# A change to a kernel

A Trainium2 kernel in raw Bass. Each change is traced through the code before it is run; then its result is given, and at the end why.

## The inputs

From the reference program:

~~~python
D_MODEL = 1024
BATCH = 1
SEQ = 512
DEPTH = 2
N_HEADS = D_MODEL // 128
HEAD_DIM = 64
ATTN_W = N_HEADS * 2 * HEAD_DIM
CONV_CH = D_MODEL
CONV_K = 31
D_FF = ((8 * D_MODEL // 3 + 255) // 256) * 256
NUM_BUCKETS = 32
MAX_DISTANCE = 128
Q_BLOCK = 128
N_BRANCH = 2
MIX_IN = 3 * ATTN_W + 2 * CONV_CH + N_BRANCH * D_MODEL
N_MOD = 9
EPS = 1e-6
kernel_name = "hybrid_diffattn_conformer_conv_macaron_adaln"
_drawn_inputs = setup_inputs
def setup_inputs(seed: int = 0) -> dict:
    key = jax.random.key(seed)
    ks = jax.random.split(key, 32)
    def nrm(k, shape, scale):
        return jax.random.normal(k, shape, jnp.float32) * scale
    def gain(k, shape):
        return 1.0 + 0.05 * jax.random.normal(k, shape, jnp.float32)
    L, D = DEPTH, D_MODEL
    return {
        "x": nrm(ks[0], (BATCH, SEQ, D), 1.0),
        "c": nrm(ks[1], (BATCH, D), 1.0),
        "ffn1_norm": gain(ks[2], (L, D)),
        "ffn1_w_in": nrm(ks[3], (L, D, 2 * D_FF), D ** -0.5),
        "ffn1_w_out": nrm(ks[4], (L, D_FF, D), D_FF ** -0.5),
        "mix_norm": gain(ks[5], (L, D)),
        "w_mix_in": nrm(ks[6], (L, D, MIX_IN), D ** -0.5),
        "lambda_q1": nrm(ks[7], (L, HEAD_DIM), 0.1),
        "lambda_k1": nrm(ks[8], (L, HEAD_DIM), 0.1),
        "lambda_q2": nrm(ks[9], (L, HEAD_DIM), 0.1),
        "lambda_k2": nrm(ks[10], (L, HEAD_DIM), 0.1),
        "subln_gain": gain(ks[11], (L, 2 * HEAD_DIM)),
        "w_attn_branch": nrm(ks[12], (L, ATTN_W, D), ATTN_W ** -0.5),
        "conv_dw": nrm(ks[13], (L, CONV_K, CONV_CH), CONV_K ** -0.5),
        "conv_dw_bias": nrm(ks[14], (L, CONV_CH), 0.02),
        "conv_ln_gain": gain(ks[15], (L, CONV_CH)),
        "conv_ln_bias": nrm(ks[16], (L, CONV_CH), 0.02),
        "w_conv_branch": nrm(ks[17], (L, CONV_CH, D), CONV_CH ** -0.5),
        "w_mix_out": nrm(ks[18], (L, D, D), D ** -0.5),
        "ffn2_norm": gain(ks[19], (L, D)),
        "ffn2_w_in": nrm(ks[20], (L, D, 2 * D_FF), D ** -0.5),
        "ffn2_w_out": nrm(ks[21], (L, D_FF, D), D_FF ** -0.5),
        "ada_w": nrm(ks[22], (L, D, N_MOD * D), 0.5 * D ** -0.5),
        "ada_b": nrm(ks[23], (L, N_MOD * D), 0.02),
        "rel_bias": nrm(ks[24], (N_HEADS, NUM_BUCKETS), 0.5),
        "final_norm": gain(ks[25], (D,)),
    }
def setup_inputs(seed=0):
    import zlib
    import numpy as np
    out = dict(_drawn_inputs(seed))
    spreads = {}
    factors = {'ffn1_norm': 5.051,
     'mix_norm': 4.316,
     'lambda_q1': 5.259,
     'lambda_k1': 59.56,
     'lambda_q2': 8.0,
     'lambda_k2': 8.0,
     'subln_gain': 6.356,
     'conv_dw_bias': 8.0,
     'conv_ln_gain': 6.245,
     'conv_ln_bias': 28.801,
     'ffn2_norm': 5.474}
    for name, (base, spread) in spreads.items():
        noise = np.random.default_rng([zlib.crc32(name.encode()), seed]).standard_normal(out[name].shape)
        drawn = base * np.exp(spread * noise) if base else spread * noise
        out[name] = __import__('jax').numpy.asarray(drawn.astype(out[name].dtype))
    for name, factor in factors.items():
        out[name] = (out[name] * factor).astype(out[name].dtype)
    return out
~~~

## The kernel

This version passes the check below. Parts that the changes do not touch are left out, as marked.

~~~python
import math
from contextlib import ExitStack
import numpy as np
import concourse.bass as bass
from concourse import mybir
from concourse.bass import ds
F32 = mybir.dt.float32
F32R = mybir.dt.float32r
ACT = mybir.ActivationFunctionType
AX = mybir.AxisListType
ALU = mybir.AluOpType
P = 128
D = 1024
TOK = 512
DEPTH = 2
HEADS = D // 128
HD = 64
CK = 31
PADL = CK - 1
FF = ((8 * D // 3 + 255) // 256) * 256
# ... lines 21 to 24 left out
KT = D // P
FT = FF // P
QB = TOK // P
# ... lines 28 to 37 left out
PH_PAIRS = dict(ffn1_in=FT, ffn1_out=12, mix=3 * HEADS, gb=KT // 2, ab=KT // 2, brb=KT // 2, mo=KT // 2, ffn2_in=FT, ffn2_out=12)
PH_USES = dict(ffn1_in=FT, ffn1_out=KT // 2, mix=3 * HEADS, gb=KT // 2, ab=KT // 2, brb=KT // 2, mo=KT // 2, ffn2_in=FT, ffn2_out=KT // 2)
def starts(sizes):
    out, at = {}, 0
# ... lines 42 to 45 left out
PAIR0, PAIRS = starts(PH_PAIRS)
USE0, USES = starts(PH_USES)
AUXN = 3 + 2
AUX_NORM = (0, 1, AUXN - 1)
# ... lines 50 to 53 left out
UNITS = 3 * KT + KT
UNIT_NORM = (0, KT, UNITS - KT)
UNIT_LN = 2 * KT
# ... lines 57 to 81 left out
def build(nc, a, onehot, out):
    ctx = ExitStack()
    names = {}
    def sem(name):
        if name not in names:
            names[name] = ctx.enter_context(nc.semaphore(name))
        return names[name]
    place = [(nc.sbuf_base + 31) // 32 * 32]
    def at(name, shape, dt, offset=None):
        size = int(np.prod(shape[1:])) * 4
        if offset is None:
            offset = place[0]
            place[0] += (size + 31) // 32 * 32
        assert offset + size <= nc.sbuf_usable_end - 64, name
        return nc.alloc_sbuf_tensor_at(name, shape, dt, offset=offset)
    KB = 1024
    X = at("x_res", [P, KT, TOK], F32)
    h0 = place[0]
    HHI = at("h_hi", [P, KT, TOK], F32R)
    HLO = at("h_lo", [P, KT, TOK], F32R)
    r0 = place[0]
    place[0] += 96 * KB
    raw = [at(f"w_raw{s}", [P, 8, P], F32) for s in range(2)]
    whi = [at(f"w_hi{s}", [P, 8, P], F32R) for s in range(2)]
    wlo = [at(f"w_lo{s}", [P, 8, P], F32R) for s in range(2)]
    SQ = at("squares", [P, TOK], F32)
    SSUM = at("running_sum", [P, TOK], F32)
    RSTD = at("rstd", [P, TOK], F32)
    t0 = place[0]
    T = [at(f"scaled{i}", [P, TOK], F32) for i in range(2)]
    JUNK = [at(f"row_junk{i}", [P, D], F32, t0 + i * 4 * KB) for i in range(2)]
    F = [at(f"full{i}", [P, TOK], F32) for i in range(2)]
# ... lines 114 to 118 left out
    OT = at("o_t", [P, TOK], F32)
# ... lines 120 to 129 left out
    AC = at("norm_scale", [P, 3, KT], F32)
    GC = at("gates", [P, 3, KT], F32)
    row_sq = at("row_squares", [P, QB], F32)
    row_var = at("row_variance", [P, QB], F32)
# ... lines 134 to 139 stand in the diff
    root_warm = at("root_warm", [P, 1], F32)
    minus_half = at("minus_half", [P, 1], F32)
    osum = at("o_square_sum", [P, QB], F32)
    ovar = at("o_variance", [P, QB], F32)
# ... lines 144 to 152 left out
    SHI = at("s_hi", [P, FT, TOK], F32R, r0)
    SLO = at("s_lo", [P, FT, TOK], F32R, r0 + FT * TOK * 4)
# ... lines 155 to 165 left out
    KLO = at("k_lo", [P, TOK], F32R, raw_at + 2 * KB)
    VT = at("v_t", [P, TOK], F32, ph + 4 * KB)
    V = at("v", [P, QB, P], F32, ph + 6 * KB)
    WT = at("weights_t", [P, QB, TOK], F32, ph + 8 * KB)
    GB = at("gate_b", [P, KT, TOK], F32, ph)
    CLO = at("conv_lo", [P, KT, TOK], F32R, ph + 16 * KB)
    PR = [[at(f"probs{par}_{m}", [P, (3 + par) * P], F32, ph + 16 * KB + par * 3 * KB + m * (3 + par) * 512)
           for m in range(2)] for par in range(2)]
    z0 = ph + 23 * KB
    Z = at("glu", [P, TOK + 32], F32, z0)
# ... lines 176 to 181 stand in the diff
    PV = [at(f"param_rows{l}", [P, P], F32, s0 + 512 * l) for l in range(DEPTH)]
    PV2 = at("param_rows2", [P, P], F32, s0 + 1024)
    OH = at("onehot_sb", [P, TOK + P], F32, s0 + 1536)
    TBR = at("table_rows", [P, BUCKETS], F32, s0 + 4096)
# ... lines 186 to 188 left out
    ACC0 = at("ada_acc_first", [P, 2 * D], F32, raw_at)
    BR = at("bias_row", [P, TOK + P], F32, s0 + 12448)
    CWR = at("tap_rows", [P, DEPTH, D], F32, h0)
    YO = at("y_rows", [P, QB, D], F32, h0)
    yroot = at("y_root", [P, QB], F32)
    yrstd = at("y_rstd", [P, QB], F32)
    bank = [ctx.enter_context(nc.psum_tensor(f"bank{i}", [P, TOK], F32)) for i in range(8)]
    G = bank[0:2]
    S = bank[2:4]
    TP = bank[4:6]
    O = bank[6]
    AUX = bank[7]
# ... lines 201 to 209 left out
    w_in = [a["ffn1_w_in"].rearrange("l (k p) f -> p (l k) f", p=P), a["ffn2_w_in"].rearrange("l (k p) f -> p (l k) f", p=P)]
# ... lines 211 to 215 left out
    w_ada = a["ada_w"].rearrange("l (k p) f -> p (l k) f", p=P)
# ... lines 217 to 224 left out
    w_raw = [sem(f"w_raw_in{s}") for s in range(2)]
    w_hi = [sem(f"w_hi_done{s}") for s in range(2)]
    w_lo = [sem(f"w_lo_done{s}") for s in range(2)]
    w_used = [sem(f"w_used{s}") for s in range(2)]
    acc_read = [sem(f"acc_read{b}") for b in range(2)]
    @block.sync
    def _(sp):
        def slab(pair, slot, src, n=8):
            sp.wait_ge(w_lo[slot], pair)
            sp.dma_start(raw[slot][:, 0:n, :], src).then_inc(w_raw[slot], 16)
        def cols(w, k0, n, c0):
            return w[:, ds(k0, n), ds(c0, P)]
        for k in range(KT):
            sp.dma_start(ADA0[:, k, D:2 * D], w_ada[:, k, D:2 * D]).then_inc(sem(f"ada0_scale{k}"), 16)
        for t in range(QB):
# ... lines 240 to 251 stand in the diff
                with sp.Fori(0, KT // 2) as i:
                    for m in range(6):
                        p = pair + PAIR0[f"ffn{w + 1}_out"] + i * 3 + m // 2
                        slab(p, m % 2, cols(w_out[w], l * FT + sum(OUTG[:m % 3]), OUTG[m % 3], i * (2 * P) + (m // 3) * P), OUTG[m % 3])
                if w == 1:
                    continue
                with sp.Fori(0, HEADS) as h:
                    for m in range(6):
                        slab(pair + PAIR0["mix"] + h * 3 + m // 2, m % 2, cols(w_mix, l * KT, 8, h * P + m * D))
                for name, wt, c0 in (("gb", w_mix, 6 * D), ("ab", w_ab, 0), ("brb", w_cb, 0), ("mo", w_mo, 0)):
                    with sp.Fori(0, KT // 2) as i:
                        for t in range(2):
                            slab(pair + PAIR0[name] + i, t, cols(wt, l * KT, 8, i * (2 * P) + t * P + c0))
        for n, t in enumerate((2, 0, 3, 1)):
            sp.wait_ge(sem("y_last"), n + 1)
            sp.wait_ge(sem(("y_scaled_act", "y_scaled_dve")[n % 2]), n // 2 + 1)
            sp.dma_start(out[0, t * P:(t + 1) * P, :], YO[:, t, :]).then_inc(sem("y_out"), 16)
        sp.wait_ge(sem("y_out"), 16 * QB)
    @block.gpsimd
    def _(pool):
        pool.memset(ident[:, :], 0.0).then_inc(sem("ident0"), 1)
        pool.memset(invd[:, :], 1.0 / D).then_inc(sem("consts"), 1)
# ... lines 274 to 280 left out
                pool.dma_start(PV[l][r:r + n, :], src).then_inc(sem("rows_in"), 16)
        pool.wait_ge(w_raw[1], 16)
        for l in range(DEPTH):
# ... lines 284 to 293 stand in the diff
                    pool.wait_ge(sem("acc_parts"), seq)
                else:
                    pool.wait_ge(sem("ada_step"), seq * KT + (k - 3))
                pool.dma_start(ada_raw[k % 4][:, :], w_ada[:, ds(layer * KT + k, 1), ds(m * D, D)].rearrange("p o f -> p (o f)"))\
                    .then_inc(sem(f"ada_in{k % 4}"), 16)
        pool.wait_ge(sem("ada0_step"), 2 * KT)
# ... lines 300 to 306 left out
        pool.wait_ge(sem("mod_summed"), 1)
        for l in range(DEPTH):
# ... lines 309 to 316 left out
            if l + 1 < DEPTH:
                with pool.Fori(0, CHUNKS_IN[1]) as g:
# ... lines 319 to 321 left out
            pool.wait_ge(sem(f"ada_in{i}"), (DEPTH * NMOD - CHUNKS_IN[1]) * (KT // 4) * 16)
    @block.scalar
    def _(act):
# ... lines 325 to 333 stand in the diff
            act.wait_ge(sem("aux_ready"), aux + 1)
            act.wait_ge(sem("unit_t"), unit)
            act.activation(RSTD[:, :], AUX[:, :], ACT.Sqrt, bias=eps[:, 0:1], scale=scale).then_inc(sem("aux_read"), 1)
        def unit_split(u, b, first, hi, func, scale, bias):
            act.wait_ge(sem("unit_t"), u + 1)
            act.wait_ge(sem("unit_lo"), u if first else u - 1)
            act.activation(F[b][:, :], T[b][:, :], func, bias=bias, scale=scale).then_inc(sem("unit_f"), 1)
            act.activation(hi, T[b][:, :], func, bias=bias, scale=scale).then_inc(sem("unit_hi"), 1)
        def unit_hi(u, b, hi, bias=0.0):
            act.wait_ge(sem("unit_t"), u + 1)
            act.activation(hi, T[b][:, :], ACT.Identity, bias=bias).then_inc(sem("unit_hi"), 1)
        def norm_units(l, k, pair):
            first = l == 0 and k == 0
            if first:
                act.wait_ge(sem("modc_ready"), 1)
            else:
                root(l * AUXN + AUX_NORM[k], l * UNITS + UNIT_NORM[k])
# ... lines 351 to 356 stand in the diff
                    w_hi_part(pair + 1, ENTRY_SPLITS[j])
        def plain_hi(n, j):
            act.wait_ge(sem("ac_ready"), n + 1)
            act.activation(tile(HHI2, j), tile(X2, j), ACT.Copy, scale=AC[:, n % 3, ds(j, 1)]).then_inc(sem("plain_hi"), 1)
        def out_gain(j):
            if j >= 2:
                act.wait_ge(sem("yt_ready"), j - 1)
            act.activation(T[j % 2][:, :], X[:, j, :], ACT.Copy, scale=PT2[:, j:j + 1]).then_inc(sem("y_gained"), 1)
        def out_copy(j):
            act.wait_ge(sem("yt_ready"), j + 1)
            act.activation(YO[:, :, j * P:(j + 1) * P], TP[j % 2][:, :].rearrange("p (t c) -> p t c", c=P), ACT.Copy)\
                .then_inc(sem("y_copied"), 1)
        def square_x(bank_use, t, n8, j):
            act.wait_ge(acc_read[t], bank_use + 1)
            act.wait_ge(sem("ssum_add"), n8 + j)
            act.activation(SQ[:, :], tile(X2, j), ACT.Square).then_inc(sem("sq_ready"), 1)
# ... lines 373 to 382 left out
        act.activation(BR[:, 0:TOK], TP[1][:, :], ACT.Copy).then_inc(sem("br_copied"), 1)
        act.activation(BR[:, TOK:TOK + P], TP[0][:, 0:P], ACT.Copy).then_inc(sem("br_copied"), 1)
# ... lines 385 to 393 left out
        w_hi_part(0, 0)
# ... lines 395 to 397 left out
        w_hi_part(0, 1)
        for j in range(1, KT):
            if j == 4:
                act.wait_ge(sem("x_back"), QB)
            plain_hi(0, j)
        for t in range(QB):
# ... lines 404 to 419 stand in the diff
            act.dma_start(BT[:, :], src).then_inc(sem("bt_in"), 16)
        for l in range(DEPTH):
# ... lines 422 to 432 stand in the diff
                    if split:
                        w_hi_part(p + 1, 0)
                    act.wait_ge(acc_read[0], u)
                    act.activation(T[0][:, :], gate[:, :], ACT.Tanh, scale=0.5).then_inc(sem("g_tanh"), 1)
# ... lines 437 to 444 stand in the diff
                    act.dma_start(BD[HEADS, :].rearrange("(p x) -> p x", p=P), BD[0, :].rearrange("(p x) -> p x", p=P))\
                        .then_inc(sem("br_again"), 16)
                    load_bias_tile(0)
# ... lines 448 to 478 left out
                def weights(i, hh):
# ... lines 480 to 490 left out
                def head_scale(hh):
                    act.wait_ge(sem("o_rstd"), hh + 1)
                    for t in range(QB):
                        act.activation(OT[:, t * P:(t + 1) * P], O[:, t * P:(t + 1) * P], ACT.Copy,
                                       scale=orstd[:, t:t + 1]).then_inc(sem("o_scaled"), 1)
# ... lines 496 to 498 left out
                def mix(h, first):
# ... lines 500 to 502 left out
                    def exps(i):
                        par, si, n = i % 2, hh * 4 + (QB - 1 - i), (i + 1) * P
                        for m in range(2):
                            act.wait_ge(sem("max_done"), si * 2 + (m + 1))
                            act.activation(PR[par][m][:, 0:n], PR[par][m][:, 0:n], ACT.Exp, bias=nmx[:, par, m:m + 1],
                                           scale=-1.0, accum_out=rsum[:, par, m:m + 1]).then_inc(sem("exp_done"), 1)
                    def first_map(i):
                        par, si, n = i % 2, hh * 4 + (QB - 1 - i), (i + 1) * P
                        act.wait_ge(sem("inv_ready"), si + 1)
                        act.activation(PR[par][0][:, 0:n], PR[par][0][:, 0:n], ACT.Copy,
                                       scale=rinv[:, par, 0:1]).then_inc(sem("first_scaled"), 1)
# ... lines 514 to 584 left out
                        act.activation(F[1][:, :], AUX[:, :], ACT.Copy).then_inc(sem("aux_read"), 1)
                    conv_norm(j, 1)
                with act.Fori(0, KT // 2) as i:
                    for t in range(2):
                        w_hi_part(l * PAIRS + PAIR0["brb"] + i + 1, t)
                        act.wait_ge(sem("merged"), l * KT + i * 2 + (t + 1))
                        act.activation(tile(MHI2, i * 2 + t), F[t][:, :], ACT.Copy).then_inc(sem("m_hi"), 1)
                with act.Fori(0, KT // 2) as i:
                    for t in range(2):
                        square_x(l * USES + USE0["mo"] + i, t, (l * 3 + 1) * KT, i * 2 + t)
                        w_hi_part(l * PAIRS + PAIR0["mo"] + i + 1, t)
                        plain_hi(l * 3 + 2, i * 2 + t)
        act.wait_ge(sem("y_means"), 1)
        act.activation(yroot[:, :], AUX[:, 0:QB], ACT.Sqrt, bias=eps[:, 0:1]).then_inc(sem("y_root"), 1)
        act.wait_ge(sem("y_rstd"), 1)
        for t in (2, 3):
            act.activation(YO[:, t, 0:D - P], YO[:, t, 0:D - P], ACT.Copy, scale=yrstd[:, t:t + 1]).then_inc(sem("y_scaled_act"), 1)
        act.wait_ge(sem("bt_in"), 16 * (DEPTH * HEADS + 1))
    @block.vector
    def _(dve):
        def w_lo_part(pair, slot, n=8):
# ... lines 606 to 615 stand in the diff
            dve.wait_ge(sem("ssum_clear"), count)
        def reciprocal(aux, r):
            dve.wait_ge(sem("aux_read"), aux + 1)
            dve.reciprocal(RSTD[:, :], RSTD[:, :]).then_inc(sem("rstd_ready"), 1)
            dve.wait_ge(sem("rstd_ready"), r)
        def unit_scale(u, b, first, src):
            dve.wait_ge(sem("unit_hi"), u if first else u - 1)
            dve.tensor_tensor(T[b][:, :], src, RSTD[:, :], ALU.mult).then_inc(sem("unit_t"), 1)
        def unit_gain(u, b, first, src, gain):
            dve.wait_ge(sem("unit_lo"), u if first else u - 1)
            dve.scalar_tensor_tensor(out=T[b][:, :], in0=src, scalar=gain, in1=RSTD[:, :],
                                     op0=ALU.mult, op1=ALU.mult).then_inc(sem("unit_t"), 1)
        def unit_lo(u, b, lo, hi, shift=None):
# ... lines 629 to 634 left out
            ins.then_inc(sem("unit_lo"), 1)
        def unit_rest(u, b, lo, hi):
            dve.wait_ge(sem("unit_hi"), u + 1)
            dve.tensor_tensor(lo, F[b][:, :], hi.bitcast(F32), ALU.subtract).then_inc(sem("unit_lo"), 1)
        def norm_scaled(l, k, j):
            unit_gain(l * UNITS + UNIT_NORM[k] + j, j % 2, j == 0, X[:, j, :], AC[:, k, j:j + 1])
        def norm_begin(l, k):
            if l == 0 and k == 0:
                dve.wait_ge(sem("aux_read"), 1)
            else:
                reciprocal(l * AUXN + AUX_NORM[k], l * RSN + RS_NORM[k])
            norm_scaled(l, k, 0)
            norm_scaled(l, k, 1)
        def norm_units(l, k, pair, rows):
            first = l == 0 and k == 0
            u = l * UNITS + UNIT_NORM[k]
            def scaled(j):
                norm_scaled(l, k, j)
            def low(j):
# ... lines 654 to 676 stand in the diff
                read_bank(1)
                scaled(4)
                w_lo_part(pair + 1, 1)
            scaled(5)
            low(4)
            scaled(6)
            low(5)
            scaled(7)
            low(6)
            low(7)
# ... lines 687 to 692 stand in the diff
            dve.tensor_copy(SHP[:, k, :, 0], sh).then_inc(sem("shift_parts"), 1)
            dve.wait_ge(sem("shift_parts"), 2 * n + 1)
            dve.tensor_tensor(SHP[:, k, :, 1], sh, SHP[:, k, :, 0].bitcast(F32), ALU.subtract).then_inc(sem("shift_parts"), 1)
        def plain_lo(n, j):
            dve.wait_ge(sem("plain_hi"), n * KT + j + 1)
            dve.scalar_tensor_tensor(out=tile(HLO2, j), in0=tile(X2, j), scalar=AC[:, n % 3, ds(j, 1)],
                                     in1=tile(HHI2, j).bitcast(F32), op0=ALU.mult, op1=ALU.subtract).then_inc(sem("plain_lo"), 1)
        def update_x(pair, slot, bank_use, t, k, j):
            dve.wait_ge(w_used[slot], pair + 1)
            dve.scalar_tensor_tensor(out=tile(X2, j), in0=G[t][:, :], scalar=GC[:, k, ds(j, 1)], in1=tile(X2, j),
                                     op0=ALU.mult, op1=ALU.add).then_inc(acc_read[t], 1)
        def add_square(n8, j):
            dve.wait_ge(sem("sq_ready"), n8 + j + 1)
            dve.wait_ge(sem("ssum_add"), n8 + j)
            dve.tensor_tensor(SSUM[:, :], SSUM[:, :], SQ[:, :], ALU.add).then_inc(sem("ssum_add"), 1)
# ... lines 708 to 722 left out
            dve.wait_ge(sem("mod_summed"), seq + 1)
# ... lines 724 to 726 left out
            dve.wait_ge(sem("ada0_step"), (n + 1) * KT)
# ... lines 728 to 739 left out
            dve.wait_ge(sem("mod_summed"), turn + 1)
# ... lines 741 to 769 left out
        def first_step(part, name, k):
            acc, cut = ACC0[:, part * D:(part + 1) * D], slice(part * D, (part + 1) * D)
            dve.wait_ge(sem(f"ada0_{name}{k}"), 16)
            if k == 0:
                dve.tensor_scalar(acc, ADA0[:, 0, cut], CA[:, 0:1], None, ALU.mult).then_inc(sem("ada0_step"), 1)
                return
            dve.wait_ge(sem("ada0_step"), (1 - part) * KT + k)
            dve.scalar_tensor_tensor(out=acc, in0=ADA0[:, k, cut], scalar=CA[:, k:k + 1], in1=acc,
                                     op0=ALU.mult, op1=ALU.add).then_inc(sem("ada0_step"), 1)
# ... lines 779 to 794 left out
        quarter_columns(KT).then_inc(sem("scale0_ready"), 1)
        dve.wait_ge(sem("scale0_ready"), 1)
# ... lines 797 to 810 left out
        dve.wait_ge(sem("mod_summed"), 1)
# ... lines 812 to 814 left out
        for l in range(DEPTH):
            for w in range(2):
                n_in, n_out = f"ffn{w + 1}_in", f"ffn{w + 1}_out"
                norm_units(l, 2 * w, l * PAIRS + PAIR0[n_in], (1.0, 1.0))
                if l == 0 and w == 0:
                    dve.wait_ge(sem("lambda_in"), 16 * 4 * DEPTH)
                    for m in range(DEPTH):
                        for n in range(2):
# ... lines 823 to 840 stand in the diff
                    if split:
                        w_lo_part(p + 1, 0)
                    dve.wait_ge(sem("g_tanh"), (l * 2 + w) * FT + i + 1)
                    dve.wait_ge(acc_read[1], u)
                    dve.scalar_tensor_tensor(out=T[1][:, :], in0=T[0][:, :], scalar=1.0, in1=banks[0][:, :],
                                             op0=ALU.add, op1=ALU.mult).then_inc(acc_read[0], 1)
                    for k in steps[:1]:
                        ada_step(seq, k)
                    w_lo_part(p + 1, 1)
                    dve.wait_ge(acc_read[0], u + 1)
                    dve.wait_ge(w_used[1], p + 1)
                    dve.wait_ge(sem("s_lo"), (l * 2 + w) * FT + i)
                    dve.tensor_tensor(F[0][:, :], banks[1][:, :], T[1][:, :], ALU.mult).then_inc(acc_read[1], 1)
                    dve.wait_ge(sem("s_hi"), (l * 2 + w) * FT + i + 1)
                    dve.tensor_tensor(tile(SLO2, i), F[0][:, :], tile(SHI2, i).bitcast(F32), ALU.subtract)\
                        .then_inc(sem("s_lo"), 1)
# ... lines 857 to 864 stand in the diff
                        seq = l * NMOD + CHUNK_SEQ[n_in] + g
                        for r in range(GROUP):
                            ffn_tile(g * GROUP + (r + PEELED), seq, GROUP_STEPS[r])
# ... lines 868 to 871 left out
                with dve.Fori(PEELED + chunks * GROUP, FT) as i:
                    ffn_tile(i)
                if l == 0 and w == 0:
                    dve.wait_ge(sem("lam_exps"), 1)
                    for n in range(DEPTH):
# ... lines 877 to 880 left out
                        dve.tensor_scalar(subg[:, n:n + 1], PT[:, n * PC + PC_SUB:n * PC + PC_SUB + 1], 1.0 - lam_init, None,
                                          ALU.mult).then_inc(sem("lam_ready"), 1)
# ... lines 883 to 967 left out
                def mix(h, first):
# ... lines 969 to 1082 left out
                            dve.wait_ge(sem("aux_read"), l * AUXN + AUX_MEAN + 1)
# ... lines 1084 to 1148 left out
    def _(pe):
        def slab(pair, slot, acc, hi, lo, k0=0, n=8, first=True, last=True, ready=None, at=()):
            pe.wait_ge(w_hi[slot], pair + 1)
            pe.wait_ge(w_lo[slot], pair + 1)
            for k in range(n):
                if ready:
                    ready(k0 + k)
                if k in at:
                    at[k]()
                wh, wl = whi[slot][:, k, :], wlo[slot][:, k, :]
                pe.matmul(acc, wh, hi[:, k0 + k, :], start=first and k == 0, stop=False)
# ... lines 1160 to 1166 stand in the diff
                    at[k]()
                for slot, n in ((1, k - lag), (0, k)):
                    if not 0 <= n < KT:
                        continue
                    if n == 0:
                        pe.wait_ge(w_hi[slot], pair + 1)
                        pe.wait_ge(w_lo[slot], pair + 1)
                        if banks is G:
                            pe.wait_ge(acc_read[slot], use)
                    if slot == 0:
                        ready(n)
# ... lines 1178 to 1212 stand in the diff
                pe.wait_ge(sem("y_copied"), j - 1)
            for t in range(QB):
                mm = pe.transpose(TP[j % 2][:, t * P:(t + 1) * P], T[j % 2][:, t * P:(t + 1) * P], ident[:, :])
            mm.then_inc(sem("yt_ready"), 1)
        def token_sums():
            pe.wait_ge(sem("ssum_add"), DEPTH * 3 * KT - 1)
            pe.wait_ge(sem("aux_read"), DEPTH * AUXN)
            for t in range(QB):
                pe.matmul(AUX[:, t:t + 1], SSUM[:, t * P:(t + 1) * P], invd[:, 0:1], start=t == 0, stop=False)
        def mean(aux, src):
            pe.wait_ge(sem("aux_read"), aux)
            pe.matmul(AUX[:, :], invd[:, :], src, start=True, stop=True).then_inc(sem("aux_ready"), 1)
        def norm_mean(aux, n8):
            pe.wait_ge(sem("row_sums"), QB)
            pe.wait_ge(sem("ssum_add"), n8)
            mean(aux, SSUM[:, :])
        def first_sum(n):
            pe.wait_ge(sem("first_parts"), n + 1)
            return pe.matmul(O[:, 0:D // 32], SELG[:, :], RED[:, :], start=True, stop=True)
# ... lines 1232 to 1234 left out
            pe.matmul(O[:, 0:D // 32], SELG[:, :], RED[:, :], start=True, stop=True).then_inc(sem("mod_summed"), 1)
# ... lines 1236 to 1249 left out
        for l in range(DEPTH):
            for h in range(HEADS):
                mm = pe.transpose(G[l][:, h * CK:(h + 1) * CK], CWR[0:CK, l, h * P:(h + 1) * P], ident[0:CK, 0:CK])
            mm.then_inc(sem("tapsp_ready"), 1)
        for n in range(2 * QB):
            t, half = n // 2, n % 2
            if n == 2 * QB - 2:
                pe.wait_ge(sem("pt_ready"), 1)
                pe.wait_ge(sem("selg"), 1)
                first_sum(0).then_inc(sem("scale0_summed"), 1)
# ... lines 1260 to 1262 left out
            for j in range(4):
                mm = pe.transpose(bank[2 + half][:, j * P:(j + 1) * P], XS[:, t, (half * 4 + j) * P:(half * 4 + j + 1) * P],
                                  ident[:, :])
            mm.then_inc(sem("xp_ready"), 1)
        pe.wait_ge(sem("pt_ready"), 1 + DEPTH)
        pe.wait_ge(sem("cw_ready"), DEPTH)
        for l in range(DEPTH):
            pe.wait_ge(sem("o_scaled"), l * HEADS * QB)
            for w in range(2):
                n_in, n_out = f"ffn{w + 1}_in", f"ffn{w + 1}_out"
                def ffn_tile(i, reads=0):
                    p = l * PAIRS + PAIR0[n_in] + i
                    u = l * USES + USE0[n_in] + i - reads
                    pe.wait_ge(acc_read[0], u)
# ... lines 1277 to 1284 stand in the diff
                        seq = l * NMOD + CHUNK_SEQ[n_in] + g
                        for r in range(GROUP):
                            ffn_tile(g * GROUP + (r + PEELED))
                            if r == 4:
                                mod_sum_parts(seq + 1)
                with pe.Fori(PEELED + chunks * GROUP, FT) as i:
                    ffn_tile(i)
# ... lines 1292 to 1308 left out
                        pe.wait_ge(sem("s_lo"), (l * 2 + w) * FT + (k0 + OUTG[g]))
# ... lines 1310 to 1320 left out
                def turn_weights(i, hh):
# ... lines 1322 to 1327 left out
                    for j in range(i + 1):
                        mm = pe.transpose(TP[i % 2][:, j * P:(j + 1) * P], PR[i % 2][0][:, j * P:(j + 1) * P], ident[:, :])
                    mm.then_inc(sem("t_ready"), 1)
                def values(hh):
                    pe.wait_ge(sem("wt_ready"), hh * 4 + 4)
                    pe.wait_ge(sem("o_scaled"), hh * QB)
                    for t in range(QB):
                        for j in range(t + 1):
                            mm = pe.matmul(O[:, t * P:(t + 1) * P], WT[:, j, t * P:(t + 1) * P], V[:, j, :],
                                           start=(j == 0), stop=(j == t))
                    mm.then_inc(sem("o_ready"), 1)
                def turn_output(hh):
                    pe.wait_ge(sem("o_scaled"), (hh + 1) * QB)
                    pe.wait_ge(sem("ao_lo"), hh)
                    for t in range(QB):
                        mm = pe.transpose(AUX[:, t * P:(t + 1) * P], OT[:, t * P:(t + 1) * P], ident[:, :])
                    mm.then_inc(sem("o_turned"), 1)
                def mix(h, first):
# ... lines 1346 to 1348 left out
                    def scores(i):
                        si, n = hh * 4 + (QB - 1 - i), (i + 1) * P
                        pe.wait_ge(sem("max_done"), si * 2)
                        for term, (q, k) in enumerate(((QHI, KHI), (QHI, KLO), (QLO, KHI))):
                            for m in range(2):
                                mm = pe.matmul(S[m][:, 0:n], q[m * HD:(m + 1) * HD, i * P:(i + 1) * P],
                                               k[m * HD:(m + 1) * HD, 0:n], start=term == 0, stop=term == 2)
                        mm.then_inc(sem("s_ready"), 1)
                    def turn_v():
                        pe.wait_ge(acc_read[0], b + 2)
                        pe.wait_ge(sem("wt_ready"), hh * 4)
                        for j in range(QB):
                            mm = pe.transpose(TP[0][:, j * P:(j + 1) * P], VT[:, j * P:(j + 1) * P], ident[:, :])
# ... lines 1362 to 1414 left out
                with pe.Fori(0, KT // 2) as i:
                    for t in range(2):
                        pe.wait_ge(acc_read[t], l * USES + USE0["brb"] + i)
                        slab(l * PAIRS + PAIR0["brb"] + i, t, G[t][:, :], CHI, CLO,
                             ready=lambda k: pe.wait_ge(sem("unit_lo"), l * UNITS + UNIT_LN + k + 1))
                with pe.Fori(0, KT // 2) as i:
                    for t in range(2):
                        pe.wait_ge(acc_read[t], l * USES + USE0["mo"] + i)
                        slab(l * PAIRS + PAIR0["mo"] + i, t, G[t][:, :], MHI, MLO,
                             ready=lambda k: pe.wait_ge(sem("m_lo"), l * KT + k + 1))
        pe.wait_ge(sem("sq_ready"), DEPTH * 3 * KT)
        for t in range(QB):
            mm = pe.matmul(AUX[:, t:t + 1], SQ[:, t * P:(t + 1) * P], invd[:, 0:1], start=False, stop=t == QB - 1)
# ... lines 1428 to 1450 left out
~~~

## The check

Each version is built for the chip and then run in the instruction-level simulator with its race detector on. The run must end, and the outputs must be finite and agree with the reference within bounds. A version can fail by a data race, a semaphore race, a deadlock, NaN or inf, wrong values, a read of memory that it has not written, or a refusal by the build. The simulator fills memory that was never written with NaN and refuses most reads of bytes that still belong to an earlier tile.

## Change 1, to the kernel above

~~~diff
--- before.py
+++ after.py
@@ -134,6 +134,7 @@
     row_rstd = at("row_rstd", [P, QB], F32)
     SHP = at("shift_parts", [P, 3, KT, 2], F32R)
     wshift = at("w_shift", [P, 2], F32)
+    wshift_next = at("w_shift_next", [P, 2], F32)
     CW = at("conv_taps", [P, DEPTH * HEADS, CK], F32)
     spare = at("spare", [P, 1], F32)
     eps = at("eps", [P, 1], F32)
@@ -176,6 +177,8 @@
     CAB = [at(f"conv_part{i}", [P, TOK], F32, z0 + 2176 + 2 * KB * i) for i in range(2)]
     whi_next = [at(f"w_hi_next{s}", [P, 8, P], F32R, r0 + 64 * KB + s * 4 * KB) for s in range(2)]
     wlo_next = [at(f"w_lo_next{s}", [P, 8, P], F32R, r0 + 72 * KB + s * 4 * KB) for s in range(2)]
+    whi_third = [at(f"w_hi_third{s}", [P, 8, P], F32R, r0 + 16 * KB + s * 4 * KB) for s in range(2)]
+    wlo_third = [at(f"w_lo_third{s}", [P, 8, P], F32R, r0 + 24 * KB + s * 4 * KB) for s in range(2)]
     ADA0 = at("ada_first", [P, KT, 2 * D], F32, r0)
     XS = at("x_rows", [P, QB, D], F32, r0 + 64 * KB)
     s0 = r0 + 80 * KB
@@ -240,12 +243,17 @@
             sp.dma_start(XS[:, t, :], a["x"][0, t * P:(t + 1) * P, :]).then_inc(sem(f"x_in{t}"), 16)
         for s in range(2):
             sp.dma_start(raw[s][:, :, :], cols(w_in[0], 0, KT, s * FF)).then_inc(w_raw[s], 16)
-        for k in range(KT):
+        for k in range(KT // 2):
+            sp.dma_start(ADA0[:, k, 0:D], w_ada[:, k, 0:D]).then_inc(sem(f"ada0_shift{k}"), 16)
+        for s in range(2):
+            sp.wait_ge(w_lo[s], 1)
+            sp.dma_start(raw[s][:, :, :], cols(w_in[0], 0, KT, P + s * FF)).then_inc(w_raw[s], 16)
+        for k in range(KT // 2, KT):
             sp.dma_start(ADA0[:, k, 0:D], w_ada[:, k, 0:D]).then_inc(sem(f"ada0_shift{k}"), 16)
         for l in range(DEPTH):
             pair = l * PAIRS
             for w in range(2):
-                with sp.Fori(1 if l + w == 0 else 0, FT) as i:
+                with sp.Fori(2 if l + w == 0 else 0, FT) as i:
                     p = pair + PAIR0[f"ffn{w + 1}_in"] + i
                     slab(p, 0, cols(w_in[w], l * KT, 8, i * P))
                     slab(p, 1, cols(w_in[w], l * KT, 8, i * P + FF))
@@ -284,10 +292,21 @@
             for n, name in enumerate(("lambda_q1", "lambda_k1", "lambda_q2", "lambda_k2")):
                 pool.dma_start(LV[:, l, n, :], bass.AP(a[name].tensor, l * HD, [[0, P], [1, HD]]))\
                     .then_inc(sem("lambda_in"), 16)
+        def pool_lo(slot, pair, hi, lo):
+            pool.wait_ge(w_hi[slot], pair + 1)
+            pool.tensor_tensor(lo[slot][:, :, :], raw[slot][:, :, :], hi[slot][:, :, :].bitcast(F32), ALU.subtract)\
+                .then_inc(w_lo[slot], 1)
+        pool.wait_ge(sem("rows_squared"), 3)
+        pool_lo(0, 1, whi_next, wlo_next)
+        pool.wait_ge(sem("rows_squared"), QB)
+        pool_lo(1, 1, whi_next, wlo_next)
         pool.wait_ge(sem("minus_half"), 1)
         pool.wait_ge(sem("row_var"), 1)
         pool.tensor_tensor(row_rstd[:, :], row_var[:, :], minus_half[:, :].to_broadcast([P, QB]), ALU.pow)\
             .then_inc(sem("row_rstd"), 1)
+        pool.wait_ge(sem("ada0_step"), KT + 4)
+        for s in range(2):
+            pool_lo(s, 2, whi_third, wlo_third)
         def ada_chunk(layer, m, seq):
             for k in range(KT):
                 if k < 4:
@@ -325,9 +344,13 @@
         def w_hi_next(slot):
             act.wait_ge(w_raw[slot], 2 * 16)
             act.activation(whi_next[slot][:, :, :], raw[slot][:, :, :], ACT.Copy).then_inc(w_hi[slot], 1)
-        def w_hi_part(pair, slot, n=8):
+        def w_hi_third(slot):
+            act.wait_ge(w_raw[slot], 3 * 16)
+            act.wait_ge(sem("ada0_step"), KT + 3)
+            act.activation(whi_third[slot][:, :, :], raw[slot][:, :, :], ACT.Copy).then_inc(w_hi[slot], 1)
+        def w_hi_part(pair, slot, n=8, used=None):
             act.wait_ge(w_raw[slot], (pair + 1) * 16)
-            act.wait_ge(w_used[slot], pair)
+            act.wait_ge(w_used[slot], pair if used is None else used)
             act.activation(whi[slot][:, 0:n, :], raw[slot][:, 0:n, :], ACT.Copy).then_inc(w_hi[slot], 1)
         def root(aux, unit, scale=1.0):
             act.activation(root_warm[:, :], eps[:, :], ACT.Sqrt)
@@ -351,6 +374,8 @@
             for j in range(KT):
                 if j < KT - 1:
                     act.wait_ge(sem("plain_read"), (l * 3 + k) * (KT - 1) + j + 1)
+                elif first:
+                    act.wait_ge(sem("plain_done"), 4)
                 unit_hi(l * UNITS + UNIT_NORM[k] + j, j % 2, HHI[:, j, :],
                         MODC[:, ds(l * (NMOD * KT) + 3 * k * KT + j, 1)])
                 if j in ENTRY_SPLITS and not first:
@@ -404,16 +429,20 @@
             if t >= 2:
                 act.wait_ge(sem("rows_squared"), t - 1)
             act.activation(JUNK[t % 2][:, :], XS[:, t, :], ACT.Square, accum_out=row_sq[:, t:t + 1]).then_inc(sem("rows_squared"), 1)
+            if t == 1:
+                act.wait_ge(sem("rows_squared"), 1)
+                w_hi_next(0)
         act.wait_ge(sem("rows_squared"), QB)
         act.activation(row_var[:, :], row_sq[:, :], ACT.Identity, bias=eps[:, 0:1], scale=1.0 / D).then_inc(sem("row_var"), 1)
-        for s in range(2):
-            w_hi_next(s)
+        w_hi_next(1)
         act.wait_ge(sem("ssum_clear"), 1)
         act.wait_ge(sem("row_rstd"), 1)
         for t in range(QB):
             act.activation(SSUM[:, t * P:(t + 1) * P], ident[:, :], ACT.Copy, scale=row_rstd[:, t:t + 1]).then_inc(sem("row_sums"), 1)
         act.wait_ge(sem("aux_ready"), 1)
         act.activation(RSTD[:, :], AUX[:, :], ACT.Copy, scale=float(D)).then_inc(sem("aux_read"), 1)
+        for s in range(2):
+            w_hi_third(s)
         def load_bias_tile(h):
             src = BD[ds(h, 1), :]
             src = bass.AP(src.tensor, src.offset + (P - 1), [[TOK + P - 1, P], [1, TOK]])
@@ -422,11 +451,25 @@
             for w in range(2):
                 n_in, n_out = f"ffn{w + 1}_in", f"ffn{w + 1}_out"
                 norm_units(l, 2 * w, l * PAIRS + PAIR0[n_in])
+                if l + w == 0:
+                    w_hi_part(3, 0, used=1)
+                    act.wait_ge(w_used[0], 3)
+                    act.wait_ge(sem("unit_lo"), KT - 1)
+                    act.activation(T[0][:, :], G[0][:, :], ACT.Tanh, scale=0.5).then_inc(sem("g_tanh"), 1)
+                    w_hi_part(3, 1, used=1)
+                    act.wait_ge(acc_read[1], 3)
+                    act.activation(SHI[:, 2, :], F[0][:, :], ACT.Copy).then_inc(sem("s_hi"), 1)
                 act.wait_ge(sem("first_gate"), l * 2 + w + 1)
                 act.activation(T[0][:, :], F[1][:, :], ACT.Tanh, scale=0.5).then_inc(sem("g_tanh"), 1)
-                w_hi_part(l * PAIRS + PAIR0[n_in] + 2, 0)
+                if l + w:
+                    w_hi_part(l * PAIRS + PAIR0[n_in] + 2, 0)
                 act.wait_ge(sem("first_s"), l * 2 + w + 1)
                 act.activation(SHI[:, 0, :], F[0][:, :], ACT.Copy).then_inc(sem("s_hi"), 1)
+                if l + w == 0:
+                    act.wait_ge(sem("second_gate"), 1)
+                    act.activation(T[0][:, :], F[1][:, :], ACT.Tanh, scale=0.5).then_inc(sem("g_tanh"), 1)
+                    act.wait_ge(sem("second_s"), 1)
+                    act.activation(SHI[:, 1, :], F[0][:, :], ACT.Copy).then_inc(sem("s_hi"), 1)
                 def ffn_tile(i, split=True, gate=G[0]):
                     p = l * PAIRS + PAIR0[n_in] + i
                     u = l * USES + USE0[n_in] + i
@@ -437,8 +480,9 @@
                     w_hi_part(p + 1, 1)
                     act.wait_ge(acc_read[1], u + 1)
                     act.activation(tile(SHI2, i), F[0][:, :], ACT.Copy).then_inc(sem("s_hi"), 1)
-                ffn_tile(1, False, TP[0])
-                with act.Fori(2, FT) as i:
+                if l + w:
+                    ffn_tile(1, False, TP[0])
+                with act.Fori(2 if l + w else 3, FT) as i:
                     ffn_tile(i)
                 if l == 0 and w == 0:
                     act.wait_ge(sem("br_out"), 16 * HEADS)
@@ -606,10 +650,6 @@
             dve.wait_ge(w_hi[slot], pair + 1)
             dve.tensor_tensor(wlo[slot][:, 0:n, :], raw[slot][:, 0:n, :], whi[slot][:, 0:n, :].bitcast(F32),
                               ALU.subtract).then_inc(w_lo[slot], 1)
-        def w_lo_next(slot):
-            dve.wait_ge(w_hi[slot], 2)
-            dve.tensor_tensor(wlo_next[slot][:, :, :], raw[slot][:, :, :], whi_next[slot][:, :, :].bitcast(F32),
-                              ALU.subtract).then_inc(w_lo[slot], 1)
         def clear_sum():
             dve.memset(SSUM[:, :], 0.0).then_inc(sem("ssum_clear"), 1)
         def sum_cleared(count):
@@ -654,23 +694,24 @@
                 unit_lo(u + j, j % 2, HLO[:, j, :], HHI[:, j, :], MODC[:, ds(l * (NMOD * KT) + (3 * k * KT + j), 1)])
             def read_bank(t):
                 dve.wait_ge(w_used[t], pair + 1)
-                dve.tensor_tensor((F[1], SQ)[t][:, :], G[t][:, :], RSTD[:, :], ALU.mult).then_inc(acc_read[t], 1)
-            if not first:
-                norm_begin(l, k)
-            low(0)
+                dve.tensor_tensor((F[1], SQ)[t][:, :], G[t][:, :], RSTD[:, :], ALU.mult).then_inc(acc_read[t], 2 if first else 1)
             if first:
-                w_lo_next(0)
-            scaled(2)
-            low(1)
-            scaled(3)
-            low(2)
-            if first:
-                w_lo_next(1)
+                low(0)
+                read_bank(0)
+                scaled(2)
+                low(1)
+                read_bank(1)
+                scaled(3)
+                low(2)
                 scaled(4)
                 low(3)
-                read_bank(0)
-                read_bank(1)
             else:
+                norm_begin(l, k)
+                low(0)
+                scaled(2)
+                low(1)
+                scaled(3)
+                low(2)
                 read_bank(0)
                 w_lo_part(pair + 1, 0)
                 low(3)
@@ -687,6 +728,10 @@
             for t in range(2):
                 dve.tensor_scalar(wshift[:, t:t + 1], S[t][:, 0:1], S[t][:, 1:2], rows[t], ALU.add, ALU.mult)\
                     .then_inc(sem("shift_read"), 1)
+                if first:
+                    dve.wait_ge(w_used[t], 2)
+                    dve.tensor_scalar(wshift_next[:, t:t + 1], (O, AUX)[t][:, 0:1], (O, AUX)[t][:, 1:2], 1.0, ALU.add, ALU.mult)\
+                        .then_inc(sem("shift_read_next"), 1)
         def shift_columns(l, k):
             n = l * 3 + k
             sh = MODC[:, l * (NMOD * KT) + 3 * k * KT:l * (NMOD * KT) + (3 * k + 1) * KT]
@@ -823,18 +868,50 @@
                             dve.tensor_tensor_reduce(LV[:, m, 2 * n, :], LV[:, m, 2 * n, :], LV[:, m, 2 * n + 1, :], 1.0, 0.0,
                                                      ALU.mult, ALU.add, lam_dot[:, 2 * m + n:2 * m + n + 1]).then_inc(sem("lam_dots"), 1)
                 f = l * 2 + w
+                if f == 0:
+                    w_lo_part(3, 0)
+                    dve.wait_ge(sem("g_tanh"), 1)
+                    dve.scalar_tensor_tensor(out=T[1][:, :], in0=T[0][:, :], scalar=1.0, in1=G[0][:, :],
+                                             op0=ALU.add, op1=ALU.mult).then_inc(acc_read[0], 1)
+                    w_lo_part(3, 1)
+                    dve.wait_ge(acc_read[0], 3)
+                    dve.wait_ge(w_used[1], 3)
+                    dve.tensor_tensor(F[0][:, :], G[1][:, :], T[1][:, :], ALU.mult).then_inc(acc_read[1], 1)
+                    dve.wait_ge(sem("s_hi"), 1)
+                    dve.tensor_tensor(SLO[:, 2, :], F[0][:, :], SHI[:, 2, :].bitcast(F32), ALU.subtract).then_inc(sem("s_lo"), 1)
                 dve.wait_ge(sem("shift_read"), 2 * (l * 3 + 2 * w + 1))
                 dve.tensor_scalar(F[1][:, :], F[1][:, :], wshift[:, 0:1], None, ALU.add).then_inc(sem("first_gate"), 1)
                 dve.wait_ge(sem("first_gate"), f + 1)
-                dve.wait_ge(sem("g_tanh"), f * FT + 1)
+                dve.wait_ge(sem("g_tanh"), f * FT + 1 if f else 2)
                 dve.scalar_tensor_tensor(out=T[1][:, :], in0=T[0][:, :], scalar=1.0, in1=F[1][:, :],
                                          op0=ALU.add, op1=ALU.mult).then_inc(sem("first_t"), 1)
-                w_lo_part(l * PAIRS + PAIR0[n_in] + 2, 0)
+                if f:
+                    w_lo_part(l * PAIRS + PAIR0[n_in] + 2, 0)
                 dve.wait_ge(sem("first_t"), f + 1)
+                if f == 0:
+                    dve.wait_ge(sem("s_lo"), 1)
                 dve.scalar_tensor_tensor(out=F[0][:, :], in0=SQ[:, :], scalar=wshift[:, 1:2], in1=T[1][:, :],
                                          op0=ALU.add, op1=ALU.mult).then_inc(sem("first_s"), 1)
-                dve.wait_ge(sem("s_hi"), f * FT + 1)
+                dve.wait_ge(sem("s_hi"), f * FT + 1 if f else 2)
                 dve.tensor_tensor(SLO[:, 0, :], F[0][:, :], SHI[:, 0, :].bitcast(F32), ALU.subtract).then_inc(sem("s_lo"), 1)
+                if f == 0:
+                    dve.wait_ge(sem("shift_read_next"), 2)
+                    dve.tensor_tensor(F[1][:, :], TP[0][:, :], RSTD[:, :], ALU.mult).then_inc(sem("second_read"), 1)
+                    dve.wait_ge(sem("first_s"), 1)
+                    dve.tensor_tensor(SQ[:, :], TP[1][:, :], RSTD[:, :], ALU.mult).then_inc(sem("second_read"), 1)
+                    dve.wait_ge(sem("second_read"), 1)
+                    dve.tensor_scalar(F[1][:, :], F[1][:, :], wshift_next[:, 0:1], None, ALU.add).then_inc(sem("second_gate"), 1)
+                    dve.wait_ge(sem("second_gate"), 1)
+                    dve.wait_ge(sem("g_tanh"), 3)
+                    dve.scalar_tensor_tensor(out=T[1][:, :], in0=T[0][:, :], scalar=1.0, in1=F[1][:, :],
+                                             op0=ALU.add, op1=ALU.mult).then_inc(sem("second_t"), 1)
+                    dve.wait_ge(sem("second_t"), 1)
+                    dve.wait_ge(sem("second_read"), 2)
+                    dve.wait_ge(sem("s_lo"), 2)
+                    dve.scalar_tensor_tensor(out=F[0][:, :], in0=SQ[:, :], scalar=wshift_next[:, 1:2], in1=T[1][:, :],
+                                             op0=ALU.add, op1=ALU.mult).then_inc(sem("second_s"), 1)
+                    dve.wait_ge(sem("s_hi"), 3)
+                    dve.tensor_tensor(SLO[:, 1, :], F[0][:, :], SHI[:, 1, :].bitcast(F32), ALU.subtract).then_inc(sem("s_lo"), 1)
                 def ffn_tile(i, seq=0, steps=(), split=True, banks=G):
                     p = l * PAIRS + PAIR0[n_in] + i
                     u = l * USES + USE0[n_in] + i
@@ -857,8 +934,9 @@
                     for k in steps[1:]:
                         ada_step(seq, k)
                 assert PEELED == 3
-                ffn_tile(1, split=False, banks=TP)
-                ffn_tile(2)
+                if f:
+                    ffn_tile(1, split=False, banks=TP)
+                    ffn_tile(2)
                 chunks = CHUNKS_IN[w] if w == 0 or l + 1 < DEPTH else 0
                 if chunks:
                     with dve.Fori(0, chunks) as g:
@@ -1160,7 +1238,7 @@
                 pe.matmul(acc, wh, lo[:, k0 + k, :], start=False, stop=False)
                 mm = pe.matmul(acc, wl, hi[:, k0 + k, :], start=False, stop=last and k == n - 1)
             mm.then_inc(w_used[slot], 1)
-        def two_slabs(pair, use, ready, shift=None, at={}, banks=G, late=False, weights=(whi, wlo)):
+        def two_slabs(pair, use, ready, shift=None, at={}, banks=G, weights=(whi, wlo)):
             lag = 4
             for k in range(KT + lag):
                 if k in at:
@@ -1178,35 +1256,60 @@
                     wh, wl, acc = weights[0][slot][:, n, :], weights[1][slot][:, n, :], banks[slot][:, :]
                     pe.matmul(acc, wh, HHI[:, n, :], start=n == 0, stop=False)
                     pe.matmul(acc, wh, HLO[:, n, :], start=False, stop=False)
-                    if shift is not None and not late:
+                    if shift is not None:
                         pe.matmul(S[slot][:, 0:2], wh, SHP[:, shift, n, :], start=n == 0, stop=False)
                         pe.matmul(S[slot][:, 0:2], wl, SHP[:, shift, n, :], start=False, stop=n == KT - 1)
                     mm = pe.matmul(acc, wl, HHI[:, n, :], start=False, stop=n == KT - 1)
                     if n == KT - 1:
-                        if not late:
-                            mm.then_inc(w_used[slot], 1)
+                        mm.then_inc(w_used[slot], 1)
                     elif shift is not None and slot == 1:
                         mm.then_inc(sem("plain_read"), 1)
-            if late:
-                norm_mean(0, 0)
-                pe.wait_ge(sem("scale0_ready"), 1)
-                first_sum(1).then_inc(sem("mod_summed"), 1)
-                pe.wait_ge(sem("shift_parts"), 2)
-                for slot in range(2):
-                    for n in range(KT):
-                        wh, wl = whi[slot][:, n, :], wlo[slot][:, n, :]
-                        pe.matmul(S[slot][:, 0:2], wh, SHP[:, shift, n, :], start=n == 0, stop=False)
-                        mm = pe.matmul(S[slot][:, 0:2], wl, SHP[:, shift, n, :], start=False, stop=n == KT - 1)
-                    mm.then_inc(w_used[slot], 1)
+        def plain_slabs(pair, banks, weights, at={}):
+            lag = 4
+            for k in range(KT + lag):
+                if k in at:
+                    at[k]()
+                for slot, n in ((1, k - lag), (0, k)):
+                    if not 0 <= n < KT:
+                        continue
+                    if n == 0:
+                        pe.wait_ge(w_hi[slot], pair + 1)
+                        pe.wait_ge(w_lo[slot], pair + 1)
+                    if slot == 0:
+                        pe.wait_ge(sem("plain_lo"), n + 1)
+                    wh, wl, acc = weights[0][slot][:, n, :], weights[1][slot][:, n, :], banks[slot][:, :]
+                    pe.matmul(acc, wh, HHI[:, n, :], start=n == 0, stop=False)
+                    pe.matmul(acc, wh, HLO[:, n, :], start=False, stop=False)
+                    mm = pe.matmul(acc, wl, HHI[:, n, :], start=False, stop=n == KT - 1)
+                    if n == KT - 1:
+                        mm.then_inc(sem("plain_done"), 1)
+                    elif pair == 1 and slot == 1:
+                        mm.then_inc(sem("plain_read"), 1)
+        def shift_product(slot, out, weights):
+            for n in range(KT):
+                pe.matmul(out[:, 0:2], weights[0][slot][:, n, :], SHP[:, 0, n, :], start=n == 0, stop=False)
+                mm = pe.matmul(out[:, 0:2], weights[1][slot][:, n, :], SHP[:, 0, n, :], start=False, stop=n == KT - 1)
+            mm.then_inc(w_used[slot], 1)
+        def first_entry():
+            nexts, thirds = (whi_next, wlo_next), (whi_third, wlo_third)
+            plain_slabs(0, G, (whi, wlo))
+            plain_slabs(1, TP, nexts, {9: lambda: norm_mean(0, 0)})
+            pe.wait_ge(sem("scale0_ready"), 1)
+            first_sum(1).then_inc(sem("mod_summed"), 1)
+            pe.wait_ge(sem("shift_parts"), 2)
+            for slot in range(2):
+                shift_product(slot, S[slot], (whi, wlo))
+            pe.wait_ge(sem("aux_read"), 1)
+            two_slabs(2, 2, lambda j: pe.wait_ge(sem("unit_lo"), j + 1), weights=thirds,
+                      at={2: lambda: shift_product(0, O, nexts), 5: lambda: shift_product(1, AUX, nexts)})
         def entry(l, k, name):
             n = l * 3 + k
             pair, use = l * PAIRS + PAIR0[name], l * USES + USE0[name]
-            if n:
-                pe.wait_ge(sem("shift_parts"), 2 * (n + 1))
+            pe.wait_ge(sem("shift_parts"), 2 * (n + 1))
             two_slabs(pair, use, lambda j: pe.wait_ge(sem("plain_lo"), n * KT + j + 1), k,
-                      {3: lambda: norm_mean(l * AUXN + AUX_NORM[k], n * KT)} if n else {}, late=n == 0)
+                      {3: lambda: norm_mean(l * AUXN + AUX_NORM[k], n * KT)})
             two_slabs(pair + 1, use + 1, lambda j: pe.wait_ge(sem("unit_lo"), l * UNITS + UNIT_NORM[k] + j + 1),
-                      banks=G if name == "mix" else TP, weights=(whi, wlo) if n else (whi_next, wlo_next))
+                      banks=G if name == "mix" else TP)
         def turn_rows(j):
             pe.wait_ge(sem("y_gained"), j + 1)
             if j >= 2:
@@ -1277,8 +1380,11 @@
                     slab(p, 0, G[0][:, :], HHI, HLO)
                     pe.wait_ge(acc_read[1], u)
                     slab(p, 1, G[1][:, :], HHI, HLO)
-                entry(l, 2 * w, n_in)
-                ffn_tile(2, reads=1)
+                if l + w:
+                    entry(l, 2 * w, n_in)
+                    ffn_tile(2, reads=1)
+                else:
+                    first_entry()
                 chunks = CHUNKS_IN[w] if w == 0 or l + 1 < DEPTH else 0
                 if chunks:
                     with pe.Fori(0, chunks) as g:
~~~

### Trace

1. The diff, hunk by hunk.
 - New `wshift_next` [P,2], 8 bytes in a 32-byte slot.
 - `whi_third`/`wlo_third` at r0+16..32 KB, over ADA0 and SHI.
 - sync: the third raw load (tile 1 columns) is placed after four shift DMAs. The loop starts at 2.
 - gpsimd: `pool_lo` makes w_lo for pairs 1 and 2.
 - scalar: `w_hi_third`, a `used` argument, reordered w_hi_next, a `plain_done` wait, and tile 2 handled before tiles 0 and 1.
 - vector: w_lo_next removed, read_bank moved with increment 2, wshift_next added, and tiles 2, 0, 1 done by hand.
 - tensor: plain_slabs, shift_product, first_entry.

2. Raw loads. Before the change, w_raw[s] got 16 from pair 0 and another 16 from `w_hi_next` waiting for 2*16. The sync loop then started at 1, so `slab(p,0)` with p=1 waited for w_lo>=1. Now pair 1 is loaded explicitly after w_lo[s]>=1, and the loop starts at i=2 with w_lo>=2. Pool's pair 1 low part increments w_lo to 2, so raw is free then. The third load raises w_raw to 48, and w_hi_third waits for 3*16. Pair 3 comes from i=3 after w_lo>=3, which is pool_lo(s,2). Counts agree.

3. Is w_lo incremented by two engines in a fixed order? Pair 0 is on vector (omitted lines, `w_lo_part(0, s)` presumably). Pair 1 on pool waits w_hi>=2, and pair 2 waits w_hi>=3. Pair 3 on vector waits w_hi[slot]>=4. ACT w_hi pair 1 needs w_raw>=32, whose DMA waited for w_lo>=1. Pair 2 needs w_raw>=48, behind w_lo>=2. Pair 3 needs w_raw>=64, behind w_lo>=3. The increments are chained, so no wait can be met by another increment.

4. Addresses. ADA0 is [P,8,2048] fp32: 64 KB at r0, 8 KB per k. r0+16..32 KB covers k=2 and k=3, both halves.
 - Readers are first_step(part,"scale"/"shift",k). Scale increments ada0_step 8 times and shift then counts from KT+1. The shift step for k waits `(1 - part)*KT + k`. Part 0 is shift: `acc = ACC0[:, 0:D]`, wait KT+k.
 - The k=3 shift step is increment KT+4. ACT's w_hi_third waits KT+3 and writes whi_third at r0+16..24 KB, which is k=2 only. Shift k=2 is increment KT+3, so that closes.
 - wlo_third at r0+24..32 KB is k=3, and pool waits KT+4. That closes too.
 - The DMA into ADA0 k=2,3 finished before those steps read it.

5. SHI is [P,22,512]: 2 KB per tile, so r0..r0+44 KB, and r0+16..32 KB is SHI tiles 8..15. The writes of tiles 8 onward come from ffn_tile(i=8). Its chain is w_used increments for pair 8 and later, and PE is in order, so two_slabs of pair 2 has completed. The pool read of whi_third ended at w_lo>=3, before pair 2's matmul. SHI 0..2 are r0..r0+6 KB, which is ADA0 k=0; that was read by the k=0 steps, long before, since ACT waits for later events. SLO is at r0+44 KB..88 KB. SLO tile 2 is r0+48..50 KB, which is ADA0 k=6. Vector itself reads shift k=6, and the steps precede (mod_summed). whi_next is at r0+64..72 and wlo_next at 72..80 KB. SLO tile i is at r0+44+2i, so tile 10 reaches r0+64: the next arrays are read by shift_product inside two_slabs of pair 2, before then.

6. XS and the next arrays. XS [P,4,1024] is at r0+64..80 KB, 4 KB per t.
 - whi_next[0] is over XS t=0, whi_next[1] over t=1, wlo_next[0] over t=2 and wlo_next[1] over t=3.
 - ACT w_hi_next(0) is issued after the square of t=1, with rows_squared>=1, so XS t=0 has been squared.
 - The other readers of XS are the PE transposes. Did the earlier code order w_hi_next after them? It stood after row squares. ACT's earlier plain_hi(0,j) reads X for every j, and X holds the copies of the transposes. `act.wait_ge(sem("x_back"), QB)` at j==4 names a count of QB. X has two halves per t (n runs over 2*QB groups of transposes), and x_back perhaps counts the other half, with the first half through another semaphore; the lines are left out. For plain_hi 4..7 to be right, the second half of every t must be copied, and 0..3 likewise need the first half. So all transposes precede in PE order.
 - whi_next[1] after rows_squared>=QB is safe for t=1.
 - Pool writes wlo_next[0] over XS t=2 after rows_squared>=3, which covers squares of t=0,1,2. It also waits w_hi[0]>=2, so the transposes are done. wlo_next[1] over t=3 waits QB. All close.

7. JUNK is at t0, over T[0], T[1] and F[0], F[1] (4 KB each). The T/F first writers are on vector. `norm_begin` for l=k=0 waits aux_read>=1, after the squares. Previously norm_units called norm_begin only if not first, so the first call is in omitted lines 797 to 814 and remains.

8. Vector norm_units first: low(0); read_bank(0) waits w_used[0]>=1. w_used[0] becomes 1 at shift_product(0,S[0]), after shift_parts>=2. Are shift_parts produced before vector enters? shift_columns(0,0) must precede, since read_bank(0) waits for w_used[0]>=1, which comes after shift_parts>=2. read_bank writes F[1] = G[0]*RSTD and SQ. The old version did likewise after low(3). acc_read[0] gains 2, then G[0] is read by tile 2, giving 3. PE two_slabs(2,2) with banks G waits acc_read[slot]>=2. ffn_tile(3) has u=3, waiting acc_read>=3. Good.

9. Deadlock trial. PE order: pair 0 plain into G, pair 1 plain into TP with norm_mean at k=9, first_sum, shift products for pair 0, then aux_read>=1, two_slabs pair 2. norm_mean waits row_sums>=4. ACT needs row_rstd from pool, whose pool_lo(1,1) needs w_hi[1]>=2 from ACT, issued before the row_rstd wait. Pool minus_half and row_var follow. ACT w_hi_next(0) needs w_raw[0]>=32: sync's pair-1 DMA waits for w_lo[0]>=1, from vector. The DMA for slot 1 needs w_lo[1]>=1. Vector's `w_lo_part(0,·)` sits before the shift steps or among them, in left-out lines; four shift loads already queued precede, needing no wait. Shift k=4..7 come after w_lo[1]>=1. If vector did w_lo_part(0,1) after shift step 4 it would stall, but the old version has the pair 0 split on ACT before the plain_hi loop, and the printed lines show no contrary placement.

10. w_hi_third waits ada0_step>=KT+3 after aux_read. Pool's KT+4 wait then pool_lo third. ACT enters norm_units: modc_ready, then unit_hi j uses plain_read>=j+1 and for j=7 plain_done>=4. plain_read increments only in pair==1, slot 1, n=0..6: seven in all. Pair 1 is PE's last plain reader of HHI tile n, since slot 1 lags slot 0. HHI tile 7 waits plain_done>=4, two from each pair. All four plain increments occur before shift products. HLO tile j is written by unit_lo after unit_hi of the same tile, so it is covered. plain_read's later base (l*3+k)*7 stays at 7.

11. PSUM. O receives first_sum(1) at columns 0..31 before shift_product(0,O). Vector reads O for the mod sum (wait mod_summed) on the way to MODC and shift_parts. Two_slabs pair 2 at k=2 waits unit_lo>=1..2 (ready(n)) first: shift_product(0,O) is called at k=2, after ready(1), that is unit_lo>=2, past the MODC reads. AUX is rewritten at k=5 after aux_read>=1. Then vector reads AUX after w_used[1]>=2. The next AUX writer is norm_mean after aux_read>=aux, but the next O/AUX writer is mod_sum_parts(1) at r==4 in the first chunk. That is behind ffn_tile(3), acc_read>=3, which vector issues after the wshift_next reads; vector completion is in its queue order, and PE waits on an increment of a later vector op. This closes.

12. w_used order. Pair 1's w_used[0] becomes 2 at shift_product(0,O), and pair 2's slot 0 completion at n=7 gives 3. w_used[1]: shift at k=5 gives 2, pair 2 gives 3. k=5's call comes before slot 1 n=7. ACT w_hi_part(3,0,used=1) writes whi[0], whose last reader was pair 0: used=1. Vector w_lo_part(3) writes wlo[slot] without its own w_used wait, but waits w_hi>=4, behind used>=1. Fine.

13. Loop dependence: vector after low(7) waits w_used[0]>=2 for wshift_next, with no waits on ACT beyond. PE at that point needs unit_lo. ACT after norm_units does w_hi_part(3,0), w_used[0]>=3, unit_lo>=KT-1, then tanh of G[0] into T[0]. T[0] was last read by unit_lo of j=6, increment 7: matches. T[1] is written by vector itself after low(7), and ACT's unit_hi j=7 read of it is before. F[0] writes: in tile 2, F[0] after g_tanh. ACT SHI tile 2 waits acc_read[1]>=3. First s_hi=1, s_lo=1.

14. Bank conflict: ACT reads G[0] while vector? Vector reads G[0] after g_tanh>=1. T[0] is rewritten by ACT's second tanh after first_gate>=1, which vector issues after the T[0] read whose increment acc_read[0] it waited on. F[1] is used as input: ACT reads F[1] (g_tanh 2), then vector rewrites F[1] after g_tanh>=2. second_read F[1] also follows first_t, which read F[1] (first_t>=1 waited). T[0] third tanh waits second_gate>=1, after first_t. F[0]: first_s waits s_lo>=1, and ACT read it at s_hi 1. second_s waits s_lo>=2, s_hi>=2. Closed.

15. Counts into loops: ffn_tile(3) in ACT needs g_tanh of 4 and acc_read[0]>=3; vector waits g_tanh>=4 and s_lo>=3, s_hi>=4. All match three hand tiles. T[0] rewritten at i=3 after acc_read[0]>=3 only: that increment was tile 2's read, but T[0] was reread by second_t. ACT has waited second_s>=1, and second_s sits after second_t. F[0] at i=3 waits s_lo>=3, and T[1] is rewritten after second_s, guarded by s_hi>=3. ACT w_hi_part(p+1,0) for i=3 is pair 4, w_used[0]>=4, from PE's ffn_tile(3). Fine.

16. TP reuse: vector reads TP twice without acc_read. The next writer of TP is attention, after vector's later increments. Does PE write whole TP before? TP pair 1 completion is implied by w_used>=2, through shift_read_next>=2. TP is written by plain_slabs with no acc_read wait; earlier users of TP include the results ACT copied into BR (br_copied), and the earlier program wrote TP only later, behind acc-less two_slabs as well. There, unit_lo>=1 implied ACT had passed those copies. Now plain_slabs(1,TP) waits w_hi[1]>=2 at slot 1; slot 0 waits w_hi[0]>=2, which ACT issues after the BR copies and after the plain_hi series. Closed. G banks held the tap transposes; pair 0 is as before, though its wait list lost `acc_read[slot]>=0`, an empty one.

17. Pool operands: tensor_tensor with raw, hi and an F32R output in SBUF is legal; no PSUM. Same-engine wlo chains carry semaphores. The pool subtraction is fp32, the same as vector's.

18. Forecast: no fault is found. The riskiest access is wlo_third/whi_third over ADA0 k=3 and k=2, closed by `ada0_step` at KT+4 and KT+3. Remaining doubt lies in the left-out startup lines, notably the place of vector's pair 0 low parts relative to the shift steps.

Verdict before the run: it passes the check (chance of passing: 77 in 100).

### Result

The version passed the check.

## Why change 1 passed

A near version deadlocked:

~~~text
DeadlockException: Deadlock detected!
simulate(): machine quiescent with 7 timeline(s) still parked — deadlock:
  The program has branches, so an instruction said to be still to come may never run.
  Core 0: ACT is stuck at I-1318 (EventSemaphore, just before kernel.py:458): plain_done (Sem176) is 4 and must be >= 5. Everything found on this core that adds to it has run; PE I-6999 (Matmult, kernel.py:1283) is the last in program order.
[cut]
~~~

From that version to this one:

~~~diff
--- before.py
+++ after.py
@@ -454,5 +454,5 @@
                 if l + w == 0:
                     w_hi_part(3, 0, used=1)
-                    act.wait_ge(sem("plain_done"), 5)
+                    act.wait_ge(w_used[0], 3)
                     act.wait_ge(sem("unit_lo"), KT - 1)
                     act.activation(T[0][:, :], G[0][:, :], ACT.Tanh, scale=0.5).then_inc(sem("g_tanh"), 1)
~~~

The riskiest place is the early use of tile 2. Scalar reads `G[0]` for the Tanh while tensor may still be accumulating pair 2 there, because `unit_lo` at 7 says nothing about tensor's progress on pair 2. `act.wait_ge(w_used[0], 3)` closes this. The three increments of `w_used[0]` in `first_entry()` are `shift_product(0, S[0], ...)`, `shift_product(0, O, nexts)` at k=2, and the last slot 0 matmul of pair 2 at k=7. Vector's own read of `G[0]` waits only for `g_tanh` at 1, so it rests on the same line.

The near version waited for `plain_done` at 5. Only `plain_slabs` adds to it, at n=7 of each slot: two calls of two, so 4. Both calls finish before pair 2 starts. The message says exactly this: 4, must be at least 5, and every increment found has run. The code's rule decides it: a wait needs a count that can be reached and an increment that stands for the awaited work. Waiting for `plain_done` at 4 instead would be reachable but would not cover pair 2 (not run). The Trainium skill's PSUM page says two engines on one bank and quadrant at once collide.

On a chip. No chip run of this version is shown, and a pass in the simulator leaves that open.

The trace in hindsight. The forecast was right. Step 10 counted four `plain_done` increments, and steps 12 and 13 gave `w_used[0]` at 3 before the Tanh, though step 13 never says that this wait guards `G[0]`.

Step 1 is false in "the third raw load (tile 1 columns)": the load placed after four shift DMAs is the second into each slot, and the third is the loop's at i=2. Step 2 is false in "another 16 from `w_hi_next` waiting for 2*16": a wait adds nothing; sync's loop at i=1 supplied that 16. Step 15 is false in "ffn_tile(3) in ACT needs g_tanh of 4": scalar raises it to 4, and vector waits for it.

Steps 3, 6, 7, 9 and 16 lean on left-out lines: vector's pair 0 splits, `x_back`, the first `norm_begin`, and the later writers of TP. The pass settles the doubt about deadlock at startup in step 9 for the simulator.

To carry over. When peeled work is moved ahead and guarded by a new semaphore, count every increment the semaphore can receive, and check that the awaited one covers the last write of the bank about to be read.
